# A change to a kernel

A Trainium2 kernel in Tile for eight cores. Each change is traced through the code before it is run; then its result is given, and at the end why.

## The inputs

From the reference program:

~~~python
D_MODEL = 2048
BATCH = 1
SEQ = 512
DEPTH = 1
GRID_W = 64
CTX_LEN = 256
MLA_HEADS = 8
MLA_NOPE = 128
MLA_ROPE = 64
MLA_V = 128
Q_LORA = 512
KV_LORA = 256
ROPE_THETA = 10000.0
Q_BLOCK = 128
ML_HEADS = 4
ML_QK = 128
ML_V = 256
ML_INNER = ML_HEADS * ML_V
ML_CONV = 3
CHUNK = 64
N_GATES = 4 * ML_HEADS
D_FF = 5632
FFN_CONV = 3
MIX_WIDTH = MLA_HEADS * MLA_V + ML_INNER
OFF_CKV = Q_LORA
OFF_KR = Q_LORA + KV_LORA
OFF_U = OFF_KR + MLA_ROPE
OFF_V = OFF_U + ML_INNER
OFF_O = OFF_V + ML_INNER
OFF_G = OFF_O + ML_INNER
IN_COLS = OFF_G + N_GATES
ALPHA = (2.0 * DEPTH) ** 0.25
BETA = (8.0 * DEPTH) ** -0.25
EPS = 1e-6
N_MOD = 6
kernel_name = "hybrid_mla_mlstm_convffn_dit"
~~~

## The kernel

This version passes the check below. Parts that the changes do not touch are left out, as marked.

~~~python
from contextlib import ExitStack
import numpy as np
import concourse.bass as bass
import concourse.tile as tile
from concourse import mybir
F32 = mybir.dt.float32
BF = mybir.dt.bfloat16
HF = mybir.dt.float16
ACTF = mybir.ActivationFunctionType
ALU = mybir.AluOpType
AX = mybir.AxisListType
ALL = ("core_a", "core_b", "hbm")
GROUPS = [list(range(8))]
ALPHA = 2.0 ** 0.25
EPS = 1e-6
OFF_U, OFF_V, OFF_O, OFF_G = 832, 1856, 2880, 3904
DFF = 5632
FC = 704
# ... lines 19 to 31 left out
def _tables():
# ... lines 33 to 42 left out
    tab = np.zeros((128, 3 * 512 + 256), np.float16)
# ... lines 44 to 51 left out
def kernel(tc: tile.TileContext, ins: dict, outs: list) -> None:
    nc = tc.nc
    V, S, P, T, Y = nc.vector, nc.scalar, nc.gpsimd, nc.tensor, nc.sync
    pid = Y.partition_id()
# ... lines 56 to 58 left out
    def bc(ap, shape):
        return ap.broadcast_to(shape)
    es = ExitStack()
    with es:
# ... lines 63 to 71 stand in the diff
                cc.wait_inc(cc.sems[0], inc, acquire=[out])
        def gather(name, out, in_):
            exchange(name, out, in_, repeat="R p f -> S p R f")
        def scatter(name, out, in_):
            exchange(name, out, in_, rearrange="R p S f -> S p R f")
# ... lines 77 to 80 left out
        csr = pw.tile([128, 2, 16], BF, name="csr")
        cst = pw.tile([128, 2, 16], F32, name="cst")
        cs = pw.tile([128, 16, 2], HF, name="cs")
        tab = pw.tile([128, 1792], HF, name="tab")
        identf = pw.tile([128, 128], F32, name="identf")
        jf = pw.tile([128, 128], F32, name="jf")
        ntri = pw.tile([128, 2, 128], F32, name="ntri")
        onesf = pw.tile([128, 128], F32, name="onesf")
        idl = pw.tile([128, 128], BF, name="idl")
        idh = pw.tile([128, 128], HF, name="idh")
        ida = pw.tile([128, 128], HF, name="ida")
        onesb = pw.tile([128, 3, 128], HF, name="onesb")
        va = pw.tile([96, 128], BF, name="va")
        vb = pw.tile([128, 128], BF, name="vb")
        VA = pw.tile([128, 96], F32, name="VA")
        VB = pw.tile([128, 128], F32, name="VB")
        wout = pw.tile([128, 2, 2048], BF, name="wout")
        xo = pw.tile([128, 2, 16, 32], BF, name="xo")
# ... lines 99 to 139 stand in the diff
        wmk = pb.tile([128, 2, 128], BF, name="wmk")
        Y.dma_start(out=wq_r[:], in_=ins["w_uq"][0].rearrange("(k p) n -> p k n", p=128))
        Y.dma_start(out=wkv[:], in_=ins["w_ukv"][0].rearrange("(k p) n -> p k n", p=128))
        Y.dma_start(out=tab[:], in_=tab_d[:])
        Y.dma_start(out=wmq[:], in_=ins["w_mq"][0, 0].rearrange("(c p) n -> p c n", p=128))
        Y.dma_start(out=wmk[:], in_=ins["w_mk"][0, 0].rearrange("(c p) n -> p c n", p=128))
        def diag_select(t, pattern, cm, op, fill, base=0):
# ... lines 147 to 157 left out
        V.tensor_scalar(ida[:], identf[:], ALPHA, None, ALU.mult)
        V.memset(onesb[:, 0, :], 1.0)
        V.memset(onesb[:, 1, :], 1.0 / 2048)
        V.memset(onesb[:, 2, :], 1.0 / 256)
        sel33 = pb.tile([33, 2, 128], F32, name="sel33")
# ... lines 163 to 170 stand in the diff
        for i in range(4):
            for k in range(16):
                T.matmul(mp[:, 2 * i:2 * i + 2], ada1[:, k, i * 128:(i + 1) * 128], cs[:, k, :], start=(k == 0), stop=(k == 15))
        ms = pb.tile([128, 8], F32, name="ms")
        mg = pb.tile([128, 8, 8], F32, name="mg")
        V.tensor_copy(ms[:], mp[:, 0:8])
# ... lines 177 to 188 stand in the diff
        V.tensor_tensor(mod1[:], mg[:].rearrange("p r (i c) -> p (r i) c", c=2), bc(VA[:, 0:32].unsqueeze(2), [128, 32, 2]), ALU.add)
        V.tensor_scalar(mod1[:, 16:32, :], mod1[:, 16:32, :], 1.0, None, ALU.add)
        hT = pw.tile([128, 16, 768], HF, name="hT", tag="A")
        for k in range(16):
            V.tensor_scalar(hT[:, k, 0:512], xT[:, k, 0:512], mod1[:, 16 + k, 0:1], mod1[:, k, 0:1], ALU.mult, ALU.add)
            if k % 2 == 0:
                P.tensor_scalar(hT[:, k, 512:768], xT[:, k, 512:768], mod1[:, 16 + k, 1:2], mod1[:, k, 1:2], ALU.mult, ALU.add)
            else:
# ... lines 197 to 222 stand in the diff
        V.scalar_tensor_tensor(u1[:], ub[:, 2:772], VB[:, 90:91], u1[:], ALU.mult, ALU.add)
        us = pb.tile([128, 770], HF, name="us")
# ... lines 225 to 230 stand in the diff
                T.matmul(zo[:, b * 128:(b + 1) * 128], hT[:, k, b * 128:(b + 1) * 128], w_o[:, k, :], start=(k == 0), stop=(k == 15))
        so = pb.tile([128, 4, 128], HF, name="so")
        S.activation(so[:].rearrange("p b d -> p (b d)"), zo[:], ACTF.Tanh, scale=0.5)
        V.tensor_scalar(so[:], so[:], 1.0, None, ALU.add)
        wg4 = pb.tile([128, 16, 4], BF, name="wg4")
        bg4 = pb.tile([128, 4], F32, name="bg4")
        V.tensor_copy(wg4[:].unsqueeze(3), wz[:, :, 512:528].rearrange("p k (g h) -> p k g h", h=4)[:, :, :, bass.ds(mh_v, 1)])
        V.tensor_copy(bg4[:].unsqueeze(2), bg16[:].rearrange("p (g h) -> p g h", h=4)[:, :, bass.ds(mh_v, 1)])
        zg = small("zg")
        zgv = zg[:, 0:24].rearrange("p (g j) -> p g j", g=4)
# ... lines 241 to 246 stand in the diff
        V.tensor_tensor(gs[:, 2:4, 2:6], zgv[:, 2:4, 2:6][:, :, ::-1], bc(bg4[:, 2:4].unsqueeze(2), [128, 2, 4]), ALU.add)
        gk = gs[:].rearrange("p (d k) j -> p k d j", k=2)
        ig, fg = gk[:, 0], gk[:, 1]
# ... lines 250 to 253 left out
        S.activation(la[:], fg, ACTF.Abs)
        S.activation(la[:], la[:], ACTF.Exp, scale=-1.0)
        S.activation(la[:], la[:], ACTF.Ln, bias=1.0)
# ... lines 257 to 285 stand in the diff
            T.matmul(ecv[:, b, :], Mn[:, b * 128:(b + 1) * 128], identf[0:33, 0:33:32], start=True, stop=True)
        ec = pb.tile([128, 4, 2], F32, name="ec")
# ... lines 288 to 313 stand in the diff
        gate1, gate2 = mod2[:, 0:16], mod2[:, 48:64]
        lnA = pw.tile([128, 16], F32, name="lnA")
        lnB = pw.tile([128, 16], F32, name="lnB")
        V.tensor_scalar(lnB[:], mod2[:, 32:48], 1.0, None, ALU.add)
        V.tensor_tensor(lnA[:], lnB[:], VB[:, 0:16], ALU.mult)
        V.tensor_tensor(lnB[:], lnB[:], VB[:, 16:32], ALU.mult)
        V.tensor_tensor(lnB[:], lnB[:], mod2[:, 16:32], ALU.add)
        ghn = pw.tile([128, 1], F32, name="ghn")
        V.tensor_scalar(ghn[:], VB[:, 92:93], 0.5, None, ALU.mult)
        wup = ins["w_up"][0].rearrange("(k p) n -> p k n", p=128)
        wg = pw.tile([128, 16, FC], BF, name="wg", tag="B")
# ... lines 325 to 424 stand in the diff
        for c in range(2):
# ... lines 426 to 438 stand in the diff
                V.tensor_tensor(Wv[:, c], Wv[:, c], bc(qk[:].unsqueeze(1), [128, 2, 512]), ALU.mult)
            else:
                for d in range(2):
                    lo, hi = (c * 128, 512) if d == 0 else (0, (c + 1) * 128)
                    V.tensor_tensor(Wv[:, c, d, lo:hi], Wv[:, c, d, lo:hi], qk[:, lo:hi], ALU.mult)
        PT = pb.tile([128, 6, 512], HF, name="PT", tag="PT")
# ... lines 445 to 452 stand in the diff
            mx = pb.tile([128, 4], F32, name="mx", tag="mx", bufs=2)
            V.tensor_reduce(mx[:, 0:1], sp[:, :, 0:384], AX.XY, ALU.max)
            V.scalar_tensor_tensor(mx[:, 1:2], mx[:, 0:1], -1.0, sc[:, q:q + 1], ALU.mult, ALU.mult)
            pr = pb.tile([128, 768], HF, name="pr", tag="pr", bufs=2)
            S.activation(pr[:].rearrange("p (h n) -> p h n", h=2), sp[:, :, 0:384], ACTF.Exp, scale=sc[:, q:q + 1], bias=mx[:, 1:2], accum_out=mx[:, 2:3])
# ... lines 458 to 475 stand in the diff
            S.copy(aT[:, h * 256:(h + 1) * 256], ap_[:, 0:256])
        def mlstm_half(h):
# ... lines 478 to 484 stand in the diff
                        T.matmul(npt[:, d, 0:129], Wv[:, c, d, b * 128:(b + 1) * 128], v1[:, c, 0:129], start=(n == 0), stop=(n == len(cl) - 1))
                rr = pb.tile([128, 2], F32, name="rr", tag="rr", bufs=2)
                S.activation(rr[:].unsqueeze(2), npt[:, :, 128:129], ACTF.Abs)
# ... lines 488 to 493 left out
            sg = pb.tile([128, 8, 4], F32, name="sg", tag="sg", bufs=2)
            gather(f"stat{h}", sg[:], st[:].rearrange("p b s -> p (b s)"))
            return sg
        def head_norm(h, sg):
# ... lines 498 to 507 left out
            for i in range(2):
                b = 2 * h + i
                hn = pb.tile([128, 128], HF, name="hn", tag="hn", bufs=2)
                V.tensor_scalar(hn[:], hmx[:, b, :], pm[:, i, 0:1], mr[:, 2, i:i + 1], ALU.subtract, ALU.mult)
                V.tensor_tensor(hn[:], hn[:], so[:, b, :], ALU.mult)
                T.transpose(tps[:, i * 128:(i + 1) * 128], hn[:], idh[:])
            S.mul(mixT[:, h * 256:(h + 1) * 256], tps[:, 0:256], ghn[:, 0:1])
        def out_half(h):
# ... lines 516 to 529 stand in the diff
                    else:
                        V.tensor_scalar(snd[:, :, d, :], src, gate1[:, d:d + 1], None, ALU.mult)
            scatter(f"rs1{h}", rcv[:], snd[:].rearrange("p s k t -> p s (k t)"))
            return rcv
        pl = es.enter_context(tc.sbuf_pool(name="pl", bufs=1))
        def layer_norm(nm, rcv, resid, n):
            w = 16 * n
            r = small(nm + "r")
            T.matmul(r[:, 0:w], ida[:], resid, start=True, stop=False)
            for i in range(8):
                T.matmul(r[:, 0:w], idh[:], rcv[:, i, :], start=False, stop=(i == 7))
            r16 = pl.tile([128, 16, n], HF, name=nm + "r16", tag="r16", bufs=2)
            sq = pl.tile([128, 16, n], BF, name=nm + "sq", tag="sq", bufs=2)
            rv = r[:, 0:w].rearrange("p (k t) -> p k t", k=16)
            S.activation(sq[:], rv, ACTF.Square)
            V.tensor_copy(r16[:], rv)
            sp = small(nm + "s")
            for j, src in ((1, sq), (0, r16)):
                for k in range(16):
                    T.matmul(sp[:, j * n:(j + 1) * n], onesb[:, 1, :], src[:, k, :], start=(k == 0), stop=(k == 15))
            m = pl.tile([128, 2, n], F32, name=nm + "m", tag="m", bufs=2)
            mh = pl.tile([128, 2, n], HF, name=nm + "mh", tag="mh", bufs=2)
            V.tensor_copy(mh[:, 0, :], sp[:, 0:n])
            S.activation(m[:, 0, :], sp[:, 0:n], ACTF.Square)
            V.tensor_tensor(m[:, 1, :], sp[:, n:2 * n], m[:, 0, :], ALU.subtract)
            V.tensor_scalar(m[:, 1, :], m[:, 1, :], 0.0, EPS, ALU.max, ALU.add)
            S.activation(m[:, 1, :], m[:, 1, :], ACTF.Ln)
            S.activation(mh[:, 1, :], m[:, 1, :], ACTF.Exp, scale=-0.5)
# ... lines 558 to 588 stand in the diff
        P.tensor_copy(wc[:, :, 0:64], wg[:, :, 640:704])
        P.tensor_copy(wc[:, :, 64:128], wu[:, :, 640:704])
        act = pe.tile([128, 6, 512], BF, name="act")
        P.memset(act[64:128, 5, :], 0.0)
        gb = pe.tile([128, 6, 514], HF, name="gb")
        P.memset(gb[:, :, 0:514:513], 0.0)
        usv = pe.tile([128, 6], F32, name="usv")
        def cv(i, f):
            j = 64 + 5 * i + f if f < 5 else 79 + i
            return j
# ... lines 599 to 605 stand in the diff
                            T.matmul(gu[:, j, :], w[:, k, f * 128:(f + 1) * 128], h2v[h][:, :, k, :], start=(k == 0), stop=(k == 15))
                    up = gu[:, 1, :]
                else:
                    for k in range(16):
                        T.matmul(gu[:, 0, :], wc[:, k, :], h2v[h][:, :, k, :], start=(k == 0), stop=(k == 15))
# ... lines 611 to 628 left out
        table_set("natural_log_exp_and_others", None)
        def down_piece(nm, tok, n):
# ... lines 631 to 639 stand in the diff
                        T.matmul(yp[:, j, :], wd[:, f, d * 128:(d + 1) * 128], tok(act[:, f, :]), start=(f == 0), stop=(f == 5))
                for j in range(per):
                    d = g * per + j
                    src = yp[:, j, :].rearrange("p (s t) -> p s t", s=8)
# ... lines 644 to 647 left out
            scatter(f"rs2{nm}", rcv[:], snd[:].rearrange("p s k t -> p s (k t)"))
            return rcv
        ov = outs[0][0].rearrange("(h r t) (q d) -> h q t r d", h=2, r=8, q=4)
        def finish(h, rcv):
# ... lines 652 to 658 stand in the diff
            fin = pe.tile([128, 512], BF, name="fin", tag="fin", bufs=2)
            V.tensor_copy(fin[:, 0:256], fp[:, 0:256])
            S.copy(fin[:, 256:512], fp[:, 256:512])
            fing = pe.tile([128, 8, 512], BF, name="fing", tag="fing", bufs=2)
# ... lines 663 to 669 left out
~~~

## The check

Each version is built for the chip and then run in the instruction-level simulator with its race detector on. The run must end, and the outputs must be finite and agree with the reference within bounds. A version can fail by a data race, a semaphore race, a deadlock, NaN or inf, wrong values, a read of memory that it has not written, or a refusal by the build. The simulator fills memory that was never written with NaN and refuses most reads of bytes that still belong to an earlier tile. Tile gives a tile its slot at its first write; tiles of one tag take their slots in the order in which the code first writes them, while other ready work may be reordered; a deadlock over slots is found when the kernel is built. The race detector takes semaphore waits and drains, with what follows from them, as order. Queue order serves between TensorE's matmuls and transposes, except in the row-tile case below; on another engine it does not order a compute instruction's write after an earlier compute instruction's read, whatever the distance. It also counts as data races, when nothing orders them, two engines on one PSUM bank and 32-partition quadrant, reads included; two matmuls from different row tiles of one tiling mode into one bank and quadrant; and two Pool instructions in which different Q7 cores both read or both write the same 16 partitions, the cores being counted from each operand's start partition. A wait on an engine's compute instruction covers its earlier compute instructions. Most reads of SBUF or PSUM bytes last written under another tensor's name are refused, padding included.

## Change 1, to the kernel above

~~~diff
--- before.py
+++ after.py
@@ -63,9 +63,9 @@
         pw = es.enter_context(tc.sbuf_pool(name="pw", bufs=1))
         ps = es.enter_context(tc.psum_pool(name="ps", bufs=3))
         def big(name, dt=F32):
-            return ps.tile([128, 1024 if dt == F32 else 2048], dt, name=name, tag="b", bufs=3)
+            return ps.tile([128, 1024 if dt == F32 else 2048], dt, name=name, tag="b", bufs=2)
         def small(name, dt=F32):
-            return ps.tile([128, 512 if dt == F32 else 1024], dt, name=name, tag="s", bufs=2)
+            return ps.tile([128, 512 if dt == F32 else 1024], dt, name=name, tag="s", bufs=4)
         def exchange(name, out, in_, **kw):
             with tc.collective(replica_groups=GROUPS, shared_outs=[out], sems=1, stream=name) as cc:
                 inc = cc.remote_dma_broadcast_einops(out, in_, remote_sem=cc.sems[0], **kw)
@@ -99,41 +99,56 @@
         dupm, swpm = tab[:, 1536:1664], tab[:, 1664:1792]
         pbs = ExitStack()
         pb = pbs.enter_context(tc.sbuf_pool(name="pb", bufs=1, side="right"))
-        for i, nm in enumerate(("c", "c_ctx")):
-            src = ins["c"][0] if i == 0 else ins["c_ctx"][:]
-            Y.dma_start(out=csr[:, i, :], in_=src.rearrange("(p k) -> p k", p=128))
+        def after(dma, inst):
+            tc.add_manual_dep(dma.ins, inst.ins.name, mybir.DependencyInfo(mybir.DependencyClass.Sync, mybir.DependencyReason.DATA), reason="paced load")
+        paced = []
+        def paced_load(out, in_, dep=None):
+            d = Y.dma_start(out=out, in_=in_)
+            if dep is not None:
+                after(d, dep)
+            if len(paced) >= 3:
+                after(d, paced[-3])
+            paced.append(d)
+        S.preload_act_table_set("silu_and_others")
+        Y.dma_start(out=csr[:, 0, :], in_=ins["c"][0].rearrange("(p k) -> p k", p=128))
+        Y.dma_start(out=csr[:, 1, :], in_=ins["c_ctx"][:].rearrange("(p k) -> p k", p=128))
+        S.dma_start(out=va[:], in_=ins["b_ada"][0].rearrange("(r c) -> r c", c=128))
+        xns = []
+        def load_x(t):
+            xt = pw.tile([128, 2048], BF, name=f"xn{t}", tag="X" if t % 2 == 0 else "R", bufs=2)
+            src = ins["x"][0, t * 128:(t + 1) * 128, :] if t < 4 else ins["ctx"][0, (t - 4) * 128:(t - 3) * 128, :]
+            Y.dma_start(out=xt[:], in_=src)
+            xns.append(xt)
+        load_x(0)
         wada = ins["w_ada"][0].rearrange("(p k) n -> p k n", k=16)
         ada1 = pw.tile([128, 16, 512], BF, name="ada1", tag="C")
-        for h in range(2):
-            Y.dma_start(out=ada1[:, h * 8:(h + 1) * 8, :], in_=wada[:, h * 8:(h + 1) * 8, bass.ds(pid * 512, 512)])
-        xn = pw.tile([128, 6, 2048], BF, name="xn", tag="A")
-        for t in range(6):
-            src = ins["x"][0, t * 128:(t + 1) * 128, :] if t < 4 else ins["ctx"][0, (t - 4) * 128:(t - 3) * 128, :]
-            Y.dma_start(out=xn[:, t, :], in_=src)
+        for h in range(4):
+            Y.dma_start(out=ada1[:, h * 4:(h + 1) * 4, :], in_=wada[:, h * 4:(h + 1) * 4, bass.ds(pid * 512, 512)])
+        for t in range(1, 6):
+            load_x(t)
         win = ins["w_in"][0].rearrange("(k p) n -> p k n", p=128)
         wz = pw.tile([128, 16, 528], BF, name="wz", tag="D")
         w_lat, w_u, w_o, w_v = (wz[:, :, 128 * i:128 * i + 128] for i in range(4))
         Y.dma_start(out=w_lat, in_=win[:, :, bass.ds(pid * 128, 128)])
         Y.dma_start(out=w_u, in_=win[:, :, bass.ds(pid * 128 + OFF_U, 128)])
+        V.memset(vb[:], 0.0)
+        bg16 = pb.tile([128, 16], BF, name="bg16")
+        Y.dma_start(out=vb[88:91, :], in_=ins["ml_conv_w"][0])
+        Y.dma_start(out=vb[91:92, :], in_=ins["ml_conv_b"][:])
+        Y.dma_start(out=vb[92:93, :], in_=ins["g_hn"][0])
+        Y.dma_start(out=vb[93:97, :], in_=ins["g_q"][0].rearrange("(r c) -> r c", c=128))
+        Y.dma_start(out=vb[97:99, :], in_=ins["g_kv"][0].rearrange("(r c) -> r c", c=128))
+        for i, nm in enumerate(["ln1_g", "ln1_b", "ln2_g", "ln2_b"]):
+            Y.dma_start(out=vb[16 * i:16 * i + 16, :], in_=ins[nm][0].rearrange("(r c) -> r c", c=128))
+        for i in range(3):
+            Y.dma_start(out=vb[64 + 5 * i:69 + 5 * i, :], in_=ins["ffn_conv_w"][0, i, 0:640].rearrange("(r c) -> r c", c=128))
+        Y.dma_start(out=vb[79:82, 0:64], in_=ins["ffn_conv_w"][0, :, 640:704])
+        Y.dma_start(out=vb[82:87, :], in_=ins["ffn_conv_b"][0, 0:640].rearrange("(r c) -> r c", c=128))
+        Y.dma_start(out=vb[87:88, 0:64], in_=ins["ffn_conv_b"][:, 640:704])
+        Y.dma_start(out=bg16[:], in_=bc(ins["b_gate"][0:1, :], [128, 16]))
         Y.dma_start(out=w_o, in_=win[:, :, bass.ds(pid * 128 + OFF_O, 128)])
         Y.dma_start(out=wz[:, :, 512:528], in_=win[:, :, OFF_G:OFF_G + 16])
         Y.dma_start(out=w_v, in_=win[:, :, bass.ds(pid * 128 + OFF_V, 128)])
-        S.dma_start(out=va[:], in_=ins["b_ada"][0].rearrange("(r c) -> r c", c=128))
-        V.memset(vb[:], 0.0)
-        bg16 = pb.tile([128, 16], BF, name="bg16")
-        S.dma_start(out=vb[88:91, :], in_=ins["ml_conv_w"][0])
-        S.dma_start(out=vb[91:92, :], in_=ins["ml_conv_b"][:])
-        S.dma_start(out=vb[92:93, :], in_=ins["g_hn"][0])
-        S.dma_start(out=vb[93:97, :], in_=ins["g_q"][0].rearrange("(r c) -> r c", c=128))
-        S.dma_start(out=vb[97:99, :], in_=ins["g_kv"][0].rearrange("(r c) -> r c", c=128))
-        for i, nm in enumerate(["ln1_g", "ln1_b", "ln2_g", "ln2_b"]):
-            S.dma_start(out=vb[16 * i:16 * i + 16, :], in_=ins[nm][0].rearrange("(r c) -> r c", c=128))
-        for i in range(3):
-            S.dma_start(out=vb[64 + 5 * i:69 + 5 * i, :], in_=ins["ffn_conv_w"][0, i, 0:640].rearrange("(r c) -> r c", c=128))
-        S.dma_start(out=vb[79:82, 0:64], in_=ins["ffn_conv_w"][0, :, 640:704])
-        S.dma_start(out=vb[82:87, :], in_=ins["ffn_conv_b"][0, 0:640].rearrange("(r c) -> r c", c=128))
-        S.dma_start(out=vb[87:88, 0:64], in_=ins["ffn_conv_b"][:, 640:704])
-        S.dma_start(out=bg16[:], in_=bc(ins["b_gate"][0:1, :], [128, 16]))
         wq_r = pb.tile([128, 4, 192], BF, name="wq_r", tag="t15", bufs=2)
         wkv = pb.tile([128, 2, 256], BF, name="wkv")
         wmq = pb.tile([128, 2, 128], BF, name="wmq")
@@ -163,8 +178,12 @@
         P.memset(sel33[:], 0.0)
         P.memset(sel33[0:1, 0, :], 1.0)
         P.memset(sel33[32:33, 1, :], 1.0)
-        GP = pb.tile([128, 2, 6, 33], F32, name="GP")
+        GP = pb.tile([128, 6, 33], F32, name="GP")
         P.memset(GP[:], 0.0)
+        Mn = pb.tile([33, 512], F32, name="Mn")
+        P.memset(Mn[:], 0.0)
+        epsT = pb.tile([128, 1], F32, name="epsT")
+        V.memset(epsT[:], EPS)
         S.activation(cst[:], csr[:], ACTF.Silu)
         V.tensor_copy(cs[:], cst[:].rearrange("p c k -> p k c"))
         mp = small("mp")
@@ -177,12 +196,15 @@
         gather("mod1", mg[:], ms[:])
         xT = pw.tile([128, 16, 768], BF, name="xT", tag="B")
         for t in range(6):
-            tp = ps.tile([128, 16, 128], BF, name="tp", tag="b", bufs=3)
-            for k in range(16):
-                T.transpose(tp[:, k, :], xn[:, t, k * 128:(k + 1) * 128], idl[:])
-            S.copy(xT[:, 0:8, t * 128:(t + 1) * 128], tp[:, 0:8, :])
-            V.tensor_copy(xT[:, 8:16, t * 128:(t + 1) * 128], tp[:, 8:16, :])
-        tv = ps.tile([128, 1024], BF, name="tv", tag="s", bufs=2)
+            for g in range(2):
+                tp = ps.tile([128, 8, 128], BF, name="tp", tag="s", bufs=4)
+                for k in range(8):
+                    T.transpose(tp[:, k, :], xns[t][:, (8 * g + k) * 128:(8 * g + k + 1) * 128], idl[:])
+                if g == 0:
+                    S.copy(xT[:, 0:8, t * 128:(t + 1) * 128], tp[:])
+                else:
+                    V.tensor_copy(xT[:, 8:16, t * 128:(t + 1) * 128], tp[:])
+        tv = ps.tile([128, 1024], BF, name="tv", tag="s", bufs=4)
         T.transpose(tv[:, 0:96], va[:], idl[0:96, 0:96])
         V.tensor_copy(VA[:], tv[:, 0:96])
         mod1 = pb.tile([128, 32, 2], F32, name="mod1")
@@ -197,26 +219,31 @@
                 S.activation(hT[:, k, 512:768], xT[:, k, 512:768], ACTF.Identity, scale=mod1[:, 16 + k, 1:2], bias=mod1[:, k, 1:2])
         for h in range(2):
             V.tensor_copy(xo[:, h], xT[:, :, bass.ds(pid_v * 32 + h * 256, 32)])
-        tv2 = ps.tile([128, 1024], BF, name="tv2", tag="s", bufs=2)
+        tv2 = ps.tile([128, 1024], BF, name="tv2", tag="s", bufs=4)
         T.transpose(tv2[:, 0:128], vb[:], idl[:])
         V.tensor_copy(VB[:], tv2[:, 0:128])
+        pe_order = ExitStack()
+        pe_order.enter_context(tc.manual_schedule(engines={mybir.EngineType.PE}))
         def proj(name, w):
-            z = big(name)
+            za, zb = small(name + "a"), small(name + "b")
             for k in range(16):
-                T.matmul(z[:, 0:512], w[:, k, :], hT[:, k, 0:512], start=(k == 0), stop=(k == 15))
-                T.matmul(z[:, 512:768], w[:, k, :], hT[:, k, 512:768], start=(k == 0), stop=(k == 15))
-            return z
+                T.matmul(za[:], w[:, k, :], hT[:, k, 0:512], start=(k == 0), stop=(k == 15))
+                T.matmul(zb[:, 0:256], w[:, k, :], hT[:, k, 512:768], start=(k == 0), stop=(k == 15))
+            return za, zb
         lat = pb.tile([128, 768], HF, name="lat", tag="t15", bufs=2)
         latg = pw.tile([128, 8, 768], HF, name="latg", tag="X", bufs=2)
-        zl = proj("zl", w_lat)
-        V.tensor_copy(lat[:, 0:384], zl[:, 0:384])
-        S.copy(lat[:, 384:768], zl[:, 384:768])
+        za, zb = proj("zl", w_lat)
+        V.tensor_copy(lat[:, 0:512], za[:])
+        S.copy(lat[:, 512:768], zb[:, 0:256])
         gather("lat", latg[:], lat[:])
+        tv2 = ps.tile([128, 1024], BF, name="tv2", tag="s", bufs=4)
+        T.transpose(tv2[:, 0:128], vb[:], idl[:])
+        V.tensor_copy(VB[:], tv2[:, 0:128])
         ub = pb.tile([128, 772], HF, name="ub", tag="s3", bufs=4)
         V.memset(ub[:], 0.0)
-        zu = proj("zu", w_u)
-        S.copy(ub[:, 1:513], zu[:, 0:512])
-        S.copy(ub[:, 515:771], zu[:, 512:768])
+        za, zb = proj("zu", w_u)
+        S.copy(ub[:, 1:513], za[:])
+        ub_done = S.copy(ub[:, 515:771], zb[:, 0:256])
         u1 = pb.tile([128, 770], F32, name="u1", tag="s3", bufs=4)
         V.tensor_scalar(u1[:], ub[:, 1:771], VB[:, 89:90], VB[:, 91:92], ALU.mult, ALU.add)
         V.scalar_tensor_tensor(u1[:], ub[:, 0:770], VB[:, 88:89], u1[:], ALU.mult, ALU.add)
@@ -225,6 +252,13 @@
         S.activation(us[:], u1[:], ACTF.Silu)
         ug = pw.tile([128, 8, 770], HF, name="ug", tag="X", bufs=2)
         gather("u", ug[:], us[:])
+        a2a = pw.tile([128, 16, 768], BF, name="a2a", tag="B")
+        a2b = pw.tile([128, 16, 256], BF, name="a2b", tag="R", bufs=2)
+        for h in range(4):
+            paced_load(a2a[:, 4 * h:4 * h + 4, :], wada[:, 4 * h:4 * h + 4, bass.ds(pid * 1024 + 4096, 768)], ub_done)
+        paced_load(a2b[:], wada[:, :, bass.ds(pid * 1024 + (4096 + 768), 256)])
+        paced_load(wout[:, 0, :], ins["w_out"][0, bass.ds(pid * 128, 128), :])
+        paced_load(wout[:, 1, :], ins["w_out"][0, bass.ds(pid * 128 + 1024, 128), :])
         zo = small("zo")
         for b in range(4):
             for k in range(16):
@@ -241,6 +275,18 @@
         for j, c in enumerate((4, 5, 0, 1, 2, 3)):
             for k in range(16):
                 T.matmul(zgv[:, :, j], hT[:, k, c * 128:(c + 1) * 128], wg4[:, k, :], start=(k == 0), stop=(k == 15))
+        v1 = pb.tile([128, 6, 130], HF, name="v1")
+        V.memset(v1[:], 1.0)
+        zv = [None, None]
+        def v_chunk(c):
+            g = c // 3
+            if zv[g] is None:
+                zv[g] = small(f"zv{g}")
+            o = (c % 3) * 128
+            for k in range(16):
+                T.matmul(zv[g][:, o:o + 128], hT[:, k, c * 128:(c + 1) * 128], w_v[:, k, :], start=(k == 0), stop=(k == 15))
+            if c % 3 == 2:
+                S.copy(v1[:, 3 * g:3 * g + 3, 0:128], zv[g][:, 0:384].rearrange("p (c d) -> p c d", c=3))
         gs = pb.tile([128, 4, 6], F32, name="gs")
         V.tensor_tensor(gs[:, 0:2, :], zgv[:, 0:2, :], bc(bg4[:, 0:2].unsqueeze(2), [128, 2, 6]), ALU.add)
         V.tensor_tensor(gs[:, 2:4, 0:2], zgv[:, 2:4, 0:2][:, :, ::-1], bc(bg4[:, 2:4].unsqueeze(2), [128, 2, 2]), ALU.add)
@@ -257,29 +303,86 @@
         V.scalar_tensor_tensor(lf[:], fg, 0.0, la[:], ALU.min, ALU.subtract)
         for d in range(2):
             V.tensor_tensor_scan(lc[:, d, :], onesf[:, 0:6], lf[:, d, :], 0.0, ALU.mult, ALU.add)
+        v_chunk(0)
+        v_chunk(1)
         Bp = small("Bp")
         Bv = Bp[:, 0:12].rearrange("p (d j) -> p d j", d=2)
         for d in range(2):
             T.matmul(Bv[:, d, :], ntri[:, d, :], lf[:, d, :], start=True, stop=False)
             T.matmul(Bv[:, d, :], onesf[:], lc[:, d, :], start=False, stop=True)
-        for d in range(2):
-            V.tensor_tensor(GP[:, d, :, 32 * d], ig[:, d, :], Bv[:, d, :], ALU.subtract)
+        Gn = pb.tile([128, 2, 6], F32, name="Gn")
+        V.tensor_tensor(Gn[:], ig, Bv, ALU.subtract)
+        V.tensor_copy(GP[:, :, 0], Gn[:, 0, :])
         Bs = pb.tile([128, 2, 6], F32, name="Bs")
         V.tensor_copy(Bs[:], Bv)
+        v_chunk(2)
+        gr = small("gr")
+        T.matmul(gr[:, 0:6], jf[:], Gn[:, 1, :], start=True, stop=True)
+        V.tensor_copy(GP[:, :, 32], gr[:, 0:6])
+        v_chunk(3)
         rp = big("rp")
         for j in range(6):
-            T.matmul(rp[0:33, j * 128:(j + 1) * 128], GP[:, 0, j, :], identf[:], start=True, stop=False)
-            T.matmul(rp[0:33, j * 128:(j + 1) * 128], GP[:, 1, j, :], jf[:], start=False, stop=True)
+            T.matmul(rp[0:33, j * 128:(j + 1) * 128], GP[:, j, :], identf[:], start=True, stop=True)
         Mr = pb.tile([33, 768], F32, name="Mr", tag="s3", bufs=4)
         V.tensor_tensor_scan(Mr[:], bc(onesf[0:33, 0:1], [33, 768]), rp[0:33, 0:768], 0.0, ALU.mult, ALU.max)
-        Mn = pb.tile([33, 512], F32, name="Mn", tag="s3", bufs=4)
-        P.memset(Mn[:], 0.0)
-        P.tensor_copy(Mn[0:1, :], Mr[0:1, 256:768])
-        P.tensor_copy(Mn[32:33, :], Mr[32:33, 256:768][:, ::-1])
-        Mb = big("Mb")
+        wq = pb.tile([128, 4, 256], HF, name="wq")
+        for k in range(4):
+            gq = VB[:, 93 + k:94 + k]
+            V.tensor_scalar(wq[:, k, 0:192], wq_r[:, k, :], gq, None, ALU.mult)
+            sv = wq_r[:, k, 128:192].rearrange("p (g h f) -> p g h f", g=2, h=2)
+            dv = wq[:, k, 192:256].rearrange("p (g h f) -> p g h f", g=2, h=2)
+            V.tensor_scalar(dv, sv[:, :, ::-1, :], gq, None, ALU.mult)
+        wkh = pb.tile([128, 2, 256], HF, name="wkh")
+        for k in range(2):
+            V.tensor_scalar(wkh[:, k, :], wkv[:, k, :], VB[:, 97 + k:98 + k], None, ALU.mult)
+        sqk = pb.tile([128, 2, 768], HF, name="sqk", tag="s3", bufs=4)
+        V.tensor_tensor(sqk[:], latg[:, 4:6, :], latg[:, 4:6, :], ALU.mult)
+        rk = big("rk")
+        for a, b in ((0, 512), (512, 768)):
+            for k in range(2):
+                T.matmul(rk[:, a:b], onesb[:, 2, :], sqk[:, k, a:b], start=(k == 0), stop=(k == 1))
+        rkv = pb.tile([128, 768], F32, name="rkv", tag="s3", bufs=4)
+        S.activation(rkv[:], rk[:, 0:768], ACTF.Ln, bias=epsT[:, 0:1])
+        rkb = pb.tile([128, 768], HF, name="rkb", tag="t15", bufs=2)
+        S.activation(rkb[:], rkv[:], ACTF.Exp, scale=-0.5)
+        ckn = pb.tile([128, 2, 768], HF, name="ckn", tag="s3", bufs=4)
+        V.tensor_tensor(ckn[:], latg[:, 4:6, :], bc(rkb[:].unsqueeze(1), [128, 2, 768]), ALU.mult)
+        Mb = []
         for d in range(2):
             rhs = Mr[:, 256:768] if d == 0 else Mr[:, 256:768][:, ::-1]
-            T.matmul(Mb[:, d * 512:(d + 1) * 512], sel33[:, d, :], rhs, start=True, stop=True)
+            m = small(f"Mb{d}")
+            T.matmul(m[:], sel33[:, d, :], rhs, start=True, stop=True)
+            Mb.append(m)
+        S.copy(Mn[0:1, :], Mr[0:1, 256:768])
+        S.copy(Mn[32:33, :], Mr[32:33, 256:768][:, ::-1])
+        Wf = pw.tile([128, 6144], HF, name="Wf", tag="C")
+        Wv = Wf[:].rearrange("p (c d t) -> p c d t", c=6, d=2)
+        def gcol(c, d):
+            j = (c + 2) % 6 if d == 0 else 5 - c
+            return Gn[:, d, j:j + 1]
+        for d in range(2):
+            for c in (4, 5):
+                S.activation(Wv[:, c, d, :], Mb[d][:], ACTF.Exp, scale=-1.0, bias=gcol(c, d))
+            Dt = pb.tile([128, 4, 128], F32, name="Dt", tag="s3", bufs=4)
+            gv = Gn[:, d, 2:6] if d == 0 else Gn[:, d, 2:6][:, ::-1]
+            V.tensor_tensor(Dt[:], Mb[d][:].rearrange("p (c t) -> p c t", c=4), bc(gv.unsqueeze(2), [128, 4, 128]), ALU.subtract)
+            sg = 1 if d == 0 else -1
+            P.affine_select(Dt[:], Dt[:], pattern=[[0, 4], [sg, 128]], compare_op=ALU.is_ge, fill=1e9, base=0, channel_multiplier=-sg)
+            for c in range(4):
+                lo, hi = ((c + 1) * 128, 512) if d == 0 else (0, c * 128)
+                if lo < hi:
+                    S.activation(Wv[:, c, d, lo:hi], Mb[d][:, lo:hi], ACTF.Exp, scale=-1.0, bias=gcol(c, d))
+            S.activation(Wf[:, d * 512:d * 512 + 4608].rearrange("p (c x) -> p c x", x=1152)[:, :, 0:128], Dt[:], ACTF.Exp, scale=-1.0)
+        qpa, qpb = small("qpa"), small("qpb")
+        for j, qp in enumerate((qpa, qpb)):
+            for k in range(4):
+                T.matmul(qp[:], wq[:, k, j * 128:(j + 1) * 128], latg[:, k, 0:512], start=(k == 0), stop=(k == 3))
+        qn = pb.tile([128, 512], HF, name="qn")
+        qr = pb.tile([128, 512], HF, name="qr")
+        S.copy(qn[:], qpa[:])
+        V.tensor_tensor(qr[:], qpb[:], tab[:, 1024:1536], ALU.mult)
+        v_chunk(4)
+        v_chunk(5)
         ecp = small("ecp")
         ecv = ecp[:, 0:8].rearrange("p (b d) -> p b d", d=2)
         for b in range(4):
@@ -288,26 +391,52 @@
         V.tensor_tensor(ec[:, :, 0], ecv[:, :, 0], Bs[:, 0, 2:6], ALU.add)
         V.tensor_tensor(ec[:, :, 1], ecv[:, :, 1], Bs[:, 1, 2:6][:, ::-1], ALU.add)
         S.activation(ec[:], ec[:], ACTF.Exp, scale=-1.0)
-        zv = big("zv")
-        for c in range(6):
+        kpa, kpb = small("kpa"), small("kpb")
+        for kp, a, b in ((kpa, 0, 512), (kpb, 512, 768)):
+            for k in range(2):
+                T.matmul(kp[:, 0:b - a], wkh[:, k, 0:128], ckn[:, k, a:b], start=(k == 0), stop=(k == 1))
+        kn = pb.tile([128, 768], HF, name="kn")
+        S.copy(kn[:, 0:512], kpa[:])
+        S.copy(kn[:, 512:768], kpb[:, 0:256])
+        kr = pb.tile([128, 768], HF, name="kr")
+        ka = small("ka")
+        T.matmul(ka[:], dupm, latg[:, 6, 0:512], start=True, stop=True)
+        kb = small("kb")
+        T.matmul(kb[:], swpm, latg[:, 6, 0:512], start=True, stop=True)
+        kc = small("kc")
+        T.matmul(kc[:, 0:256], dupm, latg[:, 6, 512:768], start=True, stop=True)
+        k1 = pb.tile([128, 512], F32, name="k1", tag="s3", bufs=4)
+        k2 = pb.tile([128, 512], F32, name="k2", tag="s3", bufs=4)
+        V.tensor_tensor(k1[:], ka[:], tab[:, 0:512], ALU.mult)
+        V.tensor_tensor(k2[:], kb[:], tab[:, 512:1024], ALU.mult)
+        S.copy(kr[:, 512:768], kc[:, 0:256])
+        V.tensor_tensor(kr[:, 0:512], k1[:], k2[:], ALU.add)
+        av = pb.tile([128, 6, 128], HF, name="av")
+        for g in range(2):
+            vps = small("vps")
+            for i in range(3):
+                c = 3 * g + i
+                for k in range(2):
+                    T.matmul(vps[:, i * 128:(i + 1) * 128], ckn[:, k, c * 128:(c + 1) * 128], wkh[:, k, 128:256], start=(k == 0), stop=(k == 1))
+            S.copy(av[:, 3 * g:3 * g + 3, :].rearrange("p c d -> p (c d)"), vps[:, 0:384])
+        sqq = pb.tile([128, 4, 512], HF, name="sqq", tag="PT")
+        V.tensor_tensor(sqq[:], latg[:, 0:4, 0:512], latg[:, 0:4, 0:512], ALU.mult)
+        rq = small("rq")
+        for t in range(4):
+            for k in range(4):
+                T.matmul(rq[:, t:t + 1], sqq[:, k, t * 128:(t + 1) * 128], onesb[:, 0, 0:1], start=(k == 0), stop=(k == 3))
+        sc = pb.tile([128, 4], F32, name="sc")
+        S.activation(sc[:], rq[:, 0:4], ACTF.Ln, scale=1.0 / 512, bias=epsT[:, 0:1])
+        S.activation(sc[:], sc[:], ACTF.Exp, scale=-0.5)
+        V.tensor_scalar(sc[:], sc[:], 192.0 ** -0.5, None, ALU.mult)
+        mp2 = small("mp2")
+        for i in range(8):
             for k in range(16):
-                T.matmul(zv[:, c * 128:(c + 1) * 128], hT[:, k, c * 128:(c + 1) * 128], w_v[:, k, :], start=(k == 0), stop=(k == 15))
-        v1 = pb.tile([128, 6, 130], HF, name="v1")
-        V.memset(v1[:], 1.0)
-        S.copy(v1[:, :, 0:128], zv[:, 0:768].rearrange("p (c d) -> p c d", c=6))
-        mp2 = small("mp2")
-        for h in range(2):
-            a2 = pw.tile([128, 16, 512], BF, name=f"ada2{h}", tag="C")
-            Y.dma_start(out=a2[:], in_=wada[:, :, bass.ds(pid * 1024 + (4096 + h * 512), 512)])
-            for i in range(4):
-                for k in range(16):
-                    T.matmul(mp2[:, 4 * h + i:4 * h + i + 1], a2[:, k, i * 128:(i + 1) * 128], cs[:, k, 0:1], start=(k == 0), stop=(k == 15))
-            if h == 0:
-                Y.dma_start(out=wout[:, 0, :], in_=ins["w_out"][0, bass.ds(pid * 128, 128), :])
-                Y.dma_start(out=wout[:, 1, :], in_=ins["w_out"][0, bass.ds(pid * 128 + 1024, 128), :])
+                w = a2a[:, k, i * 128:(i + 1) * 128] if i < 6 else a2b[:, k, (i - 6) * 128:(i - 5) * 128]
+                T.matmul(mp2[:, i:i + 1], w, cs[:, k, 0:1], start=(k == 0), stop=(k == 15))
         ms2 = pb.tile([128, 8], F32, name="ms2")
         mg2 = pb.tile([128, 8, 8], F32, name="mg2")
-        V.tensor_copy(ms2[:], mp2[:, 0:8])
+        ms2_done = V.tensor_copy(ms2[:], mp2[:, 0:8])
         gather("mod2", mg2[:], ms2[:])
         mod2 = pw.tile([128, 64], F32, name="mod2")
         V.tensor_tensor(mod2[:], mg2[:].rearrange("p r i -> p (r i)"), VA[:, 32:96], ALU.add)
@@ -325,100 +454,13 @@
         wu = pw.tile([128, 16, FC], BF, name="wu", tag="D")
         wd = pw.tile([128, 6, 2048], BF, name="wd", tag="A")
         P.memset(wd[64:128, 5, :], 0.0)
-        for q in range(4):
-            Y.dma_start(out=wg[:, q * 4:q * 4 + 4, :], in_=wup[:, q * 4:q * 4 + 4, bass.ds(pid * FC, FC)])
-        for q in range(4):
-            Y.dma_start(out=wu[:, q * 4:q * 4 + 4, :], in_=wup[:, q * 4:q * 4 + 4, bass.ds(pid * FC + DFF, FC)])
+        for q in range(8):
+            paced_load(wu[:, q * 2:q * 2 + 2, :], wup[:, q * 2:q * 2 + 2, bass.ds(pid * FC + DFF, FC)], ms2_done if q == 2 else None)
+        for q in range(8):
+            paced_load(wg[:, q * 2:q * 2 + 2, :], wup[:, q * 2:q * 2 + 2, bass.ds(pid * FC, FC)])
         for q in range(5):
-            Y.dma_start(out=wd[:, q, :], in_=ins["w_down"][0, q * 128:(q + 1) * 128, :])
-        Y.dma_start(out=wd[0:64, 5, :], in_=ins["w_down"][0, 640:704, :])
-        Wf = pw.tile([128, 6144], HF, name="Wf", tag="C")
-        Wv = Wf[:].rearrange("p (c d t) -> p c d t", c=6, d=2)
-        def gcol(c, d):
-            j = (c + 2) % 6 if d == 0 else 5 - c
-            return GP[:, d, j, 32 * d:32 * d + 1]
-        for d in range(2):
-            for c in (4, 5):
-                S.activation(Wv[:, c, d, :], Mb[:, d * 512:(d + 1) * 512], ACTF.Exp, scale=-1.0, bias=gcol(c, d))
-        for d in range(2):
-            Dt = pb.tile([128, 4, 128], F32, name="Dt", tag="s3", bufs=4)
-            gv = GP[:, d, 2:6, 32 * d] if d == 0 else GP[:, d, 2:6, 32 * d][:, ::-1]
-            V.tensor_tensor(Dt[:], Mb[:, d * 512:(d + 1) * 512].rearrange("p (c t) -> p c t", c=4), bc(gv.unsqueeze(2), [128, 4, 128]), ALU.subtract)
-            sg = 1 if d == 0 else -1
-            P.affine_select(Dt[:], Dt[:], pattern=[[0, 4], [sg, 128]], compare_op=ALU.is_ge, fill=1e9, base=0, channel_multiplier=-sg)
-            S.activation(Wf[:, d * 512:d * 512 + 4608].rearrange("p (c x) -> p c x", x=1152)[:, :, 0:128], Dt[:], ACTF.Exp, scale=-1.0)
-        for c in range(4):
-            for d in range(2):
-                lo, hi = ((c + 1) * 128, 512) if d == 0 else (0, c * 128)
-                if lo < hi:
-                    S.activation(Wv[:, c, d, lo:hi], Mb[:, d * 512 + lo:d * 512 + hi], ACTF.Exp, scale=-1.0, bias=gcol(c, d))
-        wq = pb.tile([128, 4, 256], HF, name="wq")
-        for k in range(4):
-            gq = VB[:, 93 + k:94 + k]
-            P.tensor_scalar(wq[:, k, 0:192], wq_r[:, k, :], gq, None, ALU.mult)
-            sv = wq_r[:, k, 128:192].rearrange("p (g h f) -> p g h f", g=2, h=2)
-            dv = wq[:, k, 192:256].rearrange("p (g h f) -> p g h f", g=2, h=2)
-            for h in range(2):
-                P.tensor_scalar(dv[:, :, h, :], sv[:, :, 1 - h, :], gq, None, ALU.mult)
-        wkh = pb.tile([128, 2, 256], HF, name="wkh")
-        for k in range(2):
-            P.tensor_scalar(wkh[:, k, :], wkv[:, k, :], VB[:, 97 + k:98 + k], None, ALU.mult)
-        sqk = pb.tile([128, 2, 768], HF, name="sqk", tag="s3", bufs=4)
-        V.tensor_tensor(sqk[:], latg[:, 4:6, :], latg[:, 4:6, :], ALU.mult)
-        rk = big("rk")
-        for a, b in ((0, 512), (512, 768)):
-            for k in range(2):
-                T.matmul(rk[:, a:b], onesb[:, 2, :], sqk[:, k, a:b], start=(k == 0), stop=(k == 1))
-        rkv = pb.tile([128, 768], F32, name="rkv", tag="s3", bufs=4)
-        V.tensor_scalar(rkv[:], rk[:, 0:768], EPS, None, ALU.add)
-        S.activation(rkv[:], rkv[:], ACTF.Ln)
-        rkb = pb.tile([128, 768], HF, name="rkb", tag="t15", bufs=2)
-        S.activation(rkb[:], rkv[:], ACTF.Exp, scale=-0.5)
-        ckn = pb.tile([128, 2, 768], HF, name="ckn", tag="s3", bufs=4)
-        V.tensor_tensor(ckn[:], latg[:, 4:6, :], bc(rkb[:].unsqueeze(1), [128, 2, 768]), ALU.mult)
-        qp = big("qp")
-        for j in range(2):
-            for k in range(4):
-                T.matmul(qp[:, j * 512:(j + 1) * 512], wq[:, k, j * 128:(j + 1) * 128], latg[:, k, 0:512], start=(k == 0), stop=(k == 3))
-        qn = pb.tile([128, 512], HF, name="qn")
-        qr = pb.tile([128, 512], HF, name="qr")
-        S.copy(qn[:], qp[:, 0:512])
-        V.tensor_tensor(qr[:], qp[:, 512:1024], tab[:, 1024:1536], ALU.mult)
-        kr = pb.tile([128, 768], HF, name="kr")
-        ka = big("ka")
-        T.matmul(ka[:, 0:512], dupm, latg[:, 6, 0:512], start=True, stop=True)
-        T.matmul(ka[:, 512:768], dupm, latg[:, 6, 512:768], start=True, stop=True)
-        kb = small("kb")
-        T.matmul(kb[:], swpm, latg[:, 6, 0:512], start=True, stop=True)
-        k1 = pb.tile([128, 512], F32, name="k1", tag="s3", bufs=4)
-        k2 = pb.tile([128, 512], F32, name="k2", tag="s3", bufs=4)
-        V.tensor_tensor(k1[:], ka[:, 0:512], tab[:, 0:512], ALU.mult)
-        S.copy(kr[:, 512:768], ka[:, 512:768])
-        V.tensor_tensor(k2[:], kb[:], tab[:, 512:1024], ALU.mult)
-        P.tensor_tensor(kr[:, 0:512], k1[:], k2[:], ALU.add)
-        kp = big("kp")
-        for a, b in ((0, 512), (512, 768)):
-            for k in range(2):
-                T.matmul(kp[:, a:b], wkh[:, k, 0:128], ckn[:, k, a:b], start=(k == 0), stop=(k == 1))
-        kn = pb.tile([128, 768], HF, name="kn")
-        S.copy(kn[:], kp[:, 0:768])
-        vps = big("vps")
-        for c in range(6):
-            for k in range(2):
-                T.matmul(vps[:, c * 128:(c + 1) * 128], ckn[:, k, c * 128:(c + 1) * 128], wkh[:, k, 128:256], start=(k == 0), stop=(k == 1))
-        av = pb.tile([128, 6, 128], HF, name="av")
-        S.copy(av[:].rearrange("p c d -> p (c d)"), vps[:, 0:768])
-        sqq = pb.tile([128, 4, 512], HF, name="sqq", tag="PT")
-        P.tensor_tensor(sqq[:], latg[:, 0:4, 0:512], latg[:, 0:4, 0:512], ALU.mult)
-        rq = small("rq")
-        for t in range(4):
-            for k in range(4):
-                T.matmul(rq[:, t:t + 1], sqq[:, k, t * 128:(t + 1) * 128], onesb[:, 0, 0:1], start=(k == 0), stop=(k == 3))
-        sc = pb.tile([128, 4], F32, name="sc")
-        V.tensor_scalar(sc[:], rq[:, 0:4], 1.0 / 512, EPS, ALU.mult, ALU.add)
-        S.activation(sc[:], sc[:], ACTF.Ln)
-        S.activation(sc[:], sc[:], ACTF.Exp, scale=-0.5)
-        V.tensor_scalar(sc[:], sc[:], 192.0 ** -0.5, None, ALU.mult)
+            paced_load(wd[:, q, :], ins["w_down"][0, q * 128:(q + 1) * 128, :])
+        paced_load(wd[0:64, 5, :], ins["w_down"][0, 640:704, :])
         us2 = pb.tile([128, 2, 770], HF, name="us2", tag="s3", bufs=4)
         V.tensor_copy(us2[:], ug[:, bass.ds(mh_v * 2, 2), :])
         mqk = small("mqk")
@@ -426,13 +468,14 @@
             T.matmul(mqk[:], wmq[:, c, :], us2[:, c, 0:512], start=(c == 0), stop=(c == 1))
         mq = pb.tile([128, 512], HF, name="mq")
         S.mul(mq[:], mqk[:], 128.0 ** -0.5)
-        mkp = big("mkp")
-        for a, b, o in ((0, 512, 0), (512, 768, 2)):
+        mkpa, mkpb = small("mkpa"), small("mkpb")
+        for mkp, a, b, o in ((mkpa, 0, 512, 0), (mkpb, 512, 768, 2)):
             for c in range(2):
-                T.matmul(mkp[:, a:b], wmk[:, c, :], us2[:, c, a + o:b + o], start=(c == 0), stop=(c == 1))
+                T.matmul(mkp[:, 0:b - a], wmk[:, c, :], us2[:, c, a + o:b + o], start=(c == 0), stop=(c == 1))
         mk = pb.tile([128, 768], HF, name="mk")
-        S.copy(mk[:], mkp[:, 0:768])
-        for c in (4, 5, 0, 1, 2, 3):
+        S.copy(mk[:, 0:512], mkpa[:])
+        S.copy(mk[:, 512:768], mkpb[:, 0:256])
+        def decay_scores(c):
             qk = small("qk")
             T.matmul(qk[:], mk[:, c * 128:(c + 1) * 128], mq[:], start=True, stop=True)
             if c >= 4:
@@ -445,8 +488,9 @@
         aT = pb.tile([128, 512], HF, name="aT")
         mixT = pb.tile([128, 512], HF, name="mixT")
         hmx = pb.tile([128, 4, 128], F32, name="hmx")
-        def softmax_block(q):
-            sp = ps.tile([128, 2, 512], F32, name="sp", tag="b", bufs=3)
+        probs = {}
+        def scores(q):
+            sp = ps.tile([128, 2, 512], F32, name="sp", tag="b", bufs=2)
             for h in range(2):
                 T.matmul(sp[:, h, 0:384], qn[:, q * 128:(q + 1) * 128], kn[:, h * 384:(h + 1) * 384], start=True, stop=False)
                 T.matmul(sp[:, h, 0:384], qr[:, q * 128:(q + 1) * 128], kr[:, h * 384:(h + 1) * 384], start=False, stop=True)
@@ -458,18 +502,21 @@
             V.reciprocal(mx[:, 3:4], mx[:, 2:3])
             dg = pb.tile([128, 128], HF, name="dg", tag="dg", bufs=2)
             V.tensor_scalar(dg[:], idh[:], mx[:, 3:4], None, ALU.mult)
-            tp = big("ptp")
-            for c in range(6):
-                T.matmul(tp[:, c * 128:(c + 1) * 128], pr[:, c * 128:(c + 1) * 128], dg[:], start=True, stop=True)
-            dst = PT[:, :, q * 128:(q + 1) * 128]
-            srcv = tp[:, 0:768].rearrange("p (c n) -> p c n", c=6)
-            if q % 2 == 0:
-                V.tensor_copy(dst, srcv)
-            else:
-                S.copy(dst, srcv)
-        def mla_half(h):
-            for q in (2 * h, 2 * h + 1):
-                softmax_block(q)
+            probs[q] = (pr, dg)
+        def prob_t(q):
+            pr, dg = probs[q]
+            for g in range(2):
+                tp = small("ptp")
+                for i in range(3):
+                    c = 3 * g + i
+                    T.matmul(tp[:, i * 128:(i + 1) * 128], pr[:, c * 128:(c + 1) * 128], dg[:], start=True, stop=True)
+                dst = PT[:, 3 * g:3 * g + 3, q * 128:(q + 1) * 128]
+                srcv = tp[:, 0:384].rearrange("p (c n) -> p c n", c=3)
+                if g == 0:
+                    V.tensor_copy(dst, srcv)
+                else:
+                    S.copy(dst, srcv)
+        def mla_out(h):
             ap_ = small("ap")
             for c in range(6):
                 T.matmul(ap_[:, 0:256], av[:, c, :], PT[:, c, h * 256:(h + 1) * 256], start=(c == 0), stop=(c == 5))
@@ -478,7 +525,7 @@
             st = pb.tile([128, 2, 2], F32, name="st", tag="st", bufs=2)
             for i in range(2):
                 b = 2 * h + i
-                npt = ps.tile([128, 2, 256], F32, name="npt", tag="s", bufs=2)
+                npt = ps.tile([128, 2, 256], F32, name="npt", tag="s", bufs=4)
                 for d in range(2):
                     cl = [4, 5] + (list(range(0, b + 1)) if d == 0 else list(range(b, 4)))
                     for n, c in enumerate(cl):
@@ -516,14 +563,14 @@
             hs = slice(h * 256, (h + 1) * 256)
             snd = pw.tile([128, 8, 16, 32], BF, name=f"snd{h}", tag="X", bufs=2)
             rcv = pw.tile([128, 8, 512], BF, name=f"rcv{h}", tag="R", bufs=2)
-            for g in range(4):
-                yp = ps.tile([128, 4, 256], F32, name="yp", tag="b", bufs=3)
-                for j in range(4):
-                    d = g * 4 + j
+            for g in range(8):
+                yp = ps.tile([128, 2, 256], F32, name="yp", tag="s", bufs=4)
+                for j in range(2):
+                    d = g * 2 + j
                     T.matmul(yp[:, j, :], wout[:, 0, d * 128:(d + 1) * 128], aT[:, hs], start=True, stop=False)
                     T.matmul(yp[:, j, :], wout[:, 1, d * 128:(d + 1) * 128], mixT[:, hs], start=False, stop=True)
-                for j in range(4):
-                    d = g * 4 + j
+                for j in range(2):
+                    d = g * 2 + j
                     src = yp[:, j, :].rearrange("p (s t) -> p s t", s=8)
                     if j % 2 == 0:
                         S.mul(snd[:, :, d, :], src, gate1[:, d:d + 1])
@@ -558,31 +605,49 @@
             V.tensor_tensor(r16[:], r16[:], bc(mh[:, 0:1, :], [128, 16, n]), ALU.subtract)
             V.tensor_tensor(r16[:], r16[:], bc(mh[:, 1:2, :], [128, 16, n]), ALU.mult)
             return r16
-        def affine(out, r, g, b):
-            for k in range(16):
-                e = V if k % 3 else P
-                e.tensor_scalar(out[:, k, :], r[:, k, :], g[:, k:k + 1], b[:, k:k + 1], ALU.mult, ALU.add)
+        def affine(out, r, g, b, n=32):
+            ka = 11
+            V.tensor_tensor(out[:, 0:ka], r[:, 0:ka], bc(g[:, 0:ka].unsqueeze(2), [128, ka, n]), ALU.mult)
+            for k in range(ka, 16):
+                S.activation(out[:, k, :], r[:, k, :], ACTF.Identity, scale=g[:, k:k + 1], bias=b[:, k:k + 1])
+            V.tensor_tensor(out[:, 0:ka], out[:, 0:ka], bc(b[:, 0:ka].unsqueeze(2), [128, ka, n]), ALU.add)
         x1h = pl.tile([128, 2, 16, 32], HF, name="x1h")
         def ln1_half(h, rcv):
             n1 = layer_norm(f"a{h}", rcv, xo[:, h].rearrange("p k t -> p (k t)"), 32)
             h2 = pl.tile([128, 16, 32], HF, name="h2", tag="h2", bufs=2)
             affine(h2, n1, lnA, lnB)
+            t1 = pl.tile([128, 16, 32], HF, name="t1", tag="t1", bufs=2)
+            P.tensor_tensor(t1[:], n1[:], bc(VB[:, 0:16].unsqueeze(2), [128, 16, 32]), ALU.mult)
             h2g = pw.tile([128, 8, 512], HF, name=f"h2g{h}", tag="X", bufs=2)
             gather(f"ag{h}", h2g[:], h2[:].rearrange("p k t -> p (k t)"))
-            P.tensor_tensor(x1h[:, h], n1[:], bc(VB[:, 0:16].unsqueeze(2), [128, 16, 32]), ALU.mult)
-            P.tensor_tensor(x1h[:, h], x1h[:, h], bc(VB[:, 16:32].unsqueeze(2), [128, 16, 32]), ALU.add)
+            P.tensor_tensor(x1h[:, h], t1[:], bc(VB[:, 16:32].unsqueeze(2), [128, 16, 32]), ALU.add)
             return h2g[:].rearrange("p r (k t) -> p r k t", k=16)
+        scores(0)
+        for c in (4, 5):
+            decay_scores(c)
+        scores(1)
+        for c in (0, 1):
+            decay_scores(c)
+        prob_t(0)
+        for c in (2, 3):
+            decay_scores(c)
+        prob_t(1)
         sg0 = mlstm_half(0)
-        mla_half(0)
+        scores(2)
+        mla_out(0)
+        scores(3)
+        prob_t(2)
+        prob_t(3)
         head_norm(0, sg0)
         rcv0 = out_half(0)
         sg1 = mlstm_half(1)
-        mla_half(1)
+        mla_out(1)
         head_norm(1, sg1)
         rcv1 = out_half(1)
         h2v0 = ln1_half(0, rcv0)
         h2v1 = ln1_half(1, rcv1)
         h2v = (h2v0, h2v1)
+        pe_order.close()
         pbs.close()
         pe = es.enter_context(tc.sbuf_pool(name="pe", bufs=1, side="right", reuse_waits="tile"))
         wc = pw.tile([128, 16, 128], BF, name="wc", tag="C")
@@ -599,7 +664,7 @@
         for h in range(2):
             for f in range(6):
                 n = 128 if f < 5 else 64
-                gu = ps.tile([128, 2, 256], F32, name="gu", tag="s", bufs=2)
+                gu = ps.tile([128, 2, 256], F32, name="gu", tag="s", bufs=4)
                 if f < 5:
                     for j, w in enumerate((wg, wu)):
                         for k in range(16):
@@ -631,9 +696,9 @@
             snd = pw.tile([128, 8, 16, n], BF, name=f"sd{nm}", tag="X", bufs=2)
             rcv = pw.tile([128, 8, 16 * n], BF, name=f"rd{nm}", tag="R", bufs=2)
             N = 8 * n
-            per = 1024 // N
+            per = 512 // N
             for g in range(16 // per):
-                yp = ps.tile([128, per, N], F32, name="fp", tag="b", bufs=3)
+                yp = ps.tile([128, per, N], F32, name="fp", tag="s", bufs=4)
                 for j in range(per):
                     d = g * per + j
                     for f in range(6):
@@ -652,7 +717,7 @@
             n2 = layer_norm(f"b{h}", rcv, x1h[:, h].rearrange("p k t -> p (k t)"), 32)
             ot = pe.tile([128, 16, 32], BF, name="ot", tag="ot", bufs=2)
             affine(ot, n2, VB[:, 32:48], VB[:, 48:64])
-            fp = ps.tile([128, 512], BF, name="finp", tag="s", bufs=2)
+            fp = ps.tile([128, 512], BF, name="finp", tag="s", bufs=4)
             for k in range(16):
                 q = k // 4
                 T.transpose(fp[q * 32:(q + 1) * 32, (k % 4) * 128:(k % 4 + 1) * 128], ot[:, k, :], idl[:])
~~~

### Trace

1. Hunks in order.
   - PSUM: tag "b" goes from 3 to 2 slots of two banks, tag "s" from 2 to 4 slots of one bank.
   - Loads: `after`/`paced_load` are added; `xn` in tag "A" becomes six `xn{t}` tiles in "X"/"R"; `vb` loads move to Y.
   - `GP` shrinks to [128,6,33]; `Mn` leaves "s3"; `epsT` is new.
   - `tp` is split in two; `tv2` appears twice; PE gets `manual_schedule`; `proj` returns two tiles.
   - `a2a` goes to "B", `a2b` to "R"; `v_chunk` opens `zv0`/`zv1`.
   - `Gn` and `gr` are new; the attention and decay code is reordered; `rk` and `rq` take epsilon as a bias.
   - Weight loads are paced; `scores`/`prob_t`/`mla_out` replace `mla_half`; `yp` and `fp` move to "s"; `affine` is rewritten; `t1` is new in `pl`.

2. PSUM. 2 × 2 + 4 × 1 = 8 banks, exactly the bank count. `tp` [128,8,128] BF is 2048 bytes, and `yp` [128,2,256] F32 is 2048. With `per = 512 // N` and N = 256, two rows of 1 KiB fill one bank. `zb[:, 0:256]` and `qpa[:]` fit. Closed.

3. Does PE program order deadlock on "s"? `zv0` is written in `v_chunk(0)`, (1) and (2), with `Bp` between; at most `zg`, `zv0`, `Bp` are needed at once. `v_chunk(3)` opens `zv1`; then come `Mb0`, `Mb1`, `qpa`: four slots. `qpb` needs one of `Mb0`, `Mb1` and `qpa` released; the readers of `Mb0` are ACT exponentials and the `Dt` subtraction. They need `Gn`, `Wf` and an "s3" slot, none a later matmul. `v_chunk(4)` and (5) write the slot `zv1` already holds. At the end `zv1` is freed by `S.copy`. Closed.

4. "s3", four slots: `ub`, `u1`, `Mr`, `sqk`, `rkv`, `ckn`, `Dt`, `Dt`, `k1`, `k2`, `us2`. `rkv` takes `ub`'s place and `ckn` takes `u1`'s. The first `Dt` meets `Mr`, `sqk`, `rkv`, `ckn`; `sqk` ends with the `rk` matmuls and `rkv` with `rkb`, both earlier on PE or ACT. `ckn` stays until `vps`, leaving three slots for `k1` and `k2`. No cycle.

5. "pr" and "dg" have two slots. Calls run scores 0, scores 1, prob_t 0, prob_t 1, scores 2, scores 3, prob_t 2, prob_t 3. For these slots `scores(2)` waits only for `prob_t(0)`, which precedes it. `PT` follows `sqq`, whose last readers are the `rq` matmuls, before `prob_t(0)`. Closed.

6. Large tags. "B": `xT`, `a2a`, `wg`; `wg` waits for the `mp2` matmuls. "D": `wu` waits for `v_chunk(5)`, which precedes `mp2` on PE. Paced load wu q = 2 waits for `ms2_done`, which needs `a2a` and `a2b`, loaded earlier. "X" begins with `xn0`, `xn2`, `xn4`, `latg`, `ug`. "R" begins with `xn1`, `xn3`, `xn5`, `a2b`, `rcv0`, `rcv1`. Each wait points backwards.

7. Values. `gr = jf^T Gn[:,1]` copied to `GP[:, :, 32]`, then transposed with `identf`, gives the row that `GP[:,1]` times `jf` gave, for a symmetric reversal `jf`. Columns 1 to 31 are zeroed by `P.memset(GP[:], 0.0)`. `gcol` reads `Gn[:, d, j]`, the same numbers. The second `tv2` rewrites `VB` with the same data; the `ub` convolution reads after it. `Ln(rk + epsT)` and `Ln(rq/512 + epsT)` repeat the old sums. `affine` forms r·g + b with one extra rounding for k < 11. `Mn` is zeroed before rows 0 and 32 are copied. Closed.

8. Operands. `Gn` takes one PSUM input, `Bv`; `Dt` takes one, `Mb[d]`. GpSimd `t1` reads SBUF only. `S.copy(Mn[32:33...])` starts at partition 32 on both sides. `S.preload_act_table_set("silu_and_others")` has no printed definition; the Trainium skill does not say whether that name exists.

9. SBUF space, bytes per partition. `pw` named tiles: `csr` through `xo` = 19584. Tags: A 24576, B 24576, C 16384, D 16·704·2 = 22528, X 2·(8·770·2) = 24640, R 2·8192 = 16384; sum 129088. `mod2`, `lnA`, `lnB`, `ghn` about 416. `pw` is 149088.

10. `pb`: t15 3072, `wkv` 1024, `wmq`+`wmk` 1024, `sel33` 1024, `GP` 792, `Mn` 2048, `ms`+`mg`+`mod1` 544, `us` 1540, s3 4·3080 = 12320, `so` 1024, `v1` 1560, `wq` 2048, `wkh`+`qn`+`qr` 3072, `kn`+`kr`+`av` 4608, `PT` 6144, `mq` 1024, `mk` 1536, `aT`+`mixT` 2048, `hmx` 2048, `pr` 3072, `dg` 512: 52084. Small tiles (`hn` 512, `mg2` 256, `sg` 256, `wg4` 128, `gs` 96, `epsT`, `Gn`, `Bs` and others) are put, partly at a guess, at about 1900 to 2000. `pb` is near 54000.

11. `pl`, open while `pb` is open: `r16` 2048, `sq` 2048, `m` 512, `mh` 256, `x1h` 2048, `h2` 2048, `t1` 2048: 11008.

12. Does the total fit? 149088 + 54000 + 11008 ≈ 214100. The Trainium skill's SBUF page gives about 208 KiB usable after the descriptor scratch, 212992 bytes. The excess is about 1.1 KB, before padding and the left-out tiles. Before the change: `Mn` lay inside "s3" (−2048), no `t1` (−2048), no `epsT` and `Gn` (−80), `GP` 1584 (+792): about 210700, which fits. The new `Mn` and `t1` carry the sum over the limit, since `pl` is opened before `pbs.close()`.

13. Weighing. Slot order, values and PE order close in steps 3 to 7. The space sum does not close, and it would be met at build time on every schedule. Its margin is small and the usable size is given as approximate. The expectation is a build refusal for lack of SBUF space; if the true limit is slightly larger, the riskiest new access is `qpb` under PE order, closed by the `Mb` readers that depend on no later matmul.

Verdict before the run: the build refuses it (chance of passing: 40 in 100).

### Result

The version was refused by the build.

~~~text
ValueError: Not enough space for pool "pl" with 10.75 kb per partition, max_allocated=0 in MemoryType.SB. There was 8.21875 kb per partition left
Pool allocated at kernel.py:654
~~~

## Trying a fix

Step 12 found it: `pl` wants 11008 bytes (10.75 kb), and `pw` with `pb` leaves 8416, so 2592 are missing. The new `Mn` and `t1` take 2048 each; both need shared storage, with tiles whose lives barely meet theirs: `hmx` and `sq`.

~~~diff
--- before.py
+++ after.py
@@ -181,5 +181,5 @@
         GP = pb.tile([128, 6, 33], F32, name="GP")
         P.memset(GP[:], 0.0)
-        Mn = pb.tile([33, 512], F32, name="Mn")
+        Mn = pb.tile([33, 512], F32, name="Mn", tag="hmx")
         P.memset(Mn[:], 0.0)
         epsT = pb.tile([128, 1], F32, name="epsT")
@@ -488,5 +488,5 @@
         aT = pb.tile([128, 512], HF, name="aT")
         mixT = pb.tile([128, 512], HF, name="mixT")
-        hmx = pb.tile([128, 4, 128], F32, name="hmx")
+        hmx = pb.tile([128, 4, 128], F32, name="hmx", tag="hmx")
         probs = {}
         def scores(q):
@@ -617,5 +617,5 @@
             h2 = pl.tile([128, 16, 32], HF, name="h2", tag="h2", bufs=2)
             affine(h2, n1, lnA, lnB)
-            t1 = pl.tile([128, 16, 32], HF, name="t1", tag="t1", bufs=2)
+            t1 = pl.tile([128, 16, 32], HF, name="t1", tag="sq", bufs=2)
             P.tensor_tensor(t1[:], n1[:], bc(VB[:, 0:16].unsqueeze(2), [128, 16, 32]), ALU.mult)
             h2g = pw.tile([128, 8, 512], HF, name=f"h2g{h}", tag="X", bufs=2)
~~~

`pl` falls to 8960 bytes and the room for it rises to 10464, leaving 1504. `hmx` waits for the `ecv` matmuls, earlier in PE order; `sq` of `a1` waits for matmuls of `a0`, and the second `t1` for the first one's Pool add, so no cycle appears. The remaining risk is a fault the refusal hid, in the PE order or the paced loads; slot checks had not yet run. Chance of passing: 70 in 100.

The patched version passed the check.

The run confirms that `Mn` under "hmx" and `t1` under "sq" fit together; neither hunk ran alone, and the patched version was not run on a chip. The patch cures the fault for the check. "both need shared storage" is too strong: by the arithmetic, `Mn` shared and `t1` with `bufs=1` would fit too. The cost is `t1`'s own two slots: it and `sq` now share two, and a new tile of either waits until the last use of an earlier tile frees a slot. `hmx` likewise waits for the last use of `Mn`.

## Why change 1 failed

The rule comes from the message: a pool must fit in the bytes per partition still free when it is allocated, and `pl` is allocated while `pb` is open, since `pbs.close()` comes later. Before the change two things kept the sum down: `Mn` sat in the shared "s3" slots, adding nothing of its own, and `x1h` was formed in place, without `t1`.

On a chip. The build refuses this version, so no program exists and nothing reaches a chip.

The trace in hindsight. The forecast of a build refusal was right, and step 12 decided it. Step 11's sum for `pl` is exactly the message's figure. Step 12's excess of about 1.1 KB came out larger, at 2592 bytes; it had set aside padding and left-out tiles. Step 10's small tiles were partly a guess, as was step 7's symmetric `jf`, whose construction is left out; the equality in that step holds for any `jf`. The result settles step 13's doubt: the room left was too small, though the message does not state the usable size. The patched version keeps `S.preload_act_table_set("silu_and_others")` and passes, which settles step 8's doubt about that name. It also passed with the PSUM and slot order judged in steps 2 to 6, to which it adds the shared slots of `Mn` with `hmx` and of `t1` with `sq`.

To carry over. When a change takes a tile out of a shared tag or adds a tile with slots of its own, add up in bytes every pool open at the same time, at the moment the last one is allocated.
